# A change to a kernel

A Trainium2 kernel in raw Bass. Each change is traced through the code before it is run; then its result is given, and at the end why.

## The inputs

From the reference program:

~~~python
D_MODEL = 1024
BATCH = 1
SEQ = 256
DEPTH = 1
DEC_BATCH = 8
DEC_SEQ = 1
PAST_LEN = 2048
PAGE_SIZE = 128
RET_HEADS = 8
RET_DV = D_MODEL // RET_HEADS
RET_DK = RET_DV
RET_WIDTH = RET_HEADS * RET_DV
RET_CHUNK = 128
ROPE_BASE = 10000.0
RET_GN_EPS = 1e-5
RWKV_HEAD = 64
RWKV_HEADS = D_MODEL // RWKV_HEAD
RWKV_WIDTH = RWKV_HEADS * RWKV_HEAD
LORA_DECAY = max(32, int(round(D_MODEL ** 0.5 * 1.8 / 32)) * 32)
LORA_A = max(32, int(round(D_MODEL ** 0.5 * 1.8 / 32)) * 32)
LORA_G = max(32, int(round(D_MODEL ** 0.8 * 0.6 / 32)) * 32)
RWKV_GN_EPS = 64e-5
OFF_Q = 0
OFF_K = OFF_Q + RET_HEADS * RET_DK
OFF_V = OFF_K + RET_HEADS * RET_DK
OFF_GSW = OFF_V + RET_WIDTH
OFF_SHIFT = OFF_GSW + RET_WIDTH
N_SHIFT = 3 * RWKV_WIDTH + LORA_DECAY + LORA_A + LORA_G
OFF_GATE_A = OFF_SHIFT + N_SHIFT
OFF_GATE_B = OFF_GATE_A + D_MODEL
N_IN = OFF_GATE_B + D_MODEL
N_GROUPS = 4
EXPERTS_PER_GROUP = 8
N_EXPERTS = N_GROUPS * EXPERTS_PER_GROUP
TOP_K = 2
D_EXPERT = 256
~~~

The reference program's inputs, by name, type and shape:

~~~text
x_prompt: float32 [1, 256, 1024]
x_sample: float32 [8, 1, 1024]
state_ret: float32 [1, 8, 8, 128, 128]
state_rwkv: float32 [1, 8, 16, 64, 64]
state_shift: float32 [1, 8, 1024]
norm_mix: float32 [1, 1024]
w_in: float32 [1, 1024, 9504]
mu_shift: float32 [1, 3360]
ret_gn_w: float32 [1, 1024]
rwkv_w0: float32 [1, 1024]
rwkv_w2: float32 [1, 64, 1024]
rwkv_a0: float32 [1, 1024]
rwkv_a2: float32 [1, 64, 1024]
rwkv_g2: float32 [1, 160, 1024]
rwkv_k_k: float32 [1, 1024]
rwkv_k_a: float32 [1, 1024]
rwkv_r_k: float32 [1, 16, 64]
rwkv_lnx_w: float32 [1, 1024]
rwkv_lnx_b: float32 [1, 1024]
w_out: float32 [1, 1024, 1024]
norm_ffn: float32 [1, 1024]
router_group_w: float32 [1, 1024, 4]
router_group_b: float32 [1, 4]
router_expert_w: float32 [1, 1024, 32]
router_expert_b: float32 [1, 32]
expert_w_gate: float32 [1, 32, 1024, 256]
expert_w_up: float32 [1, 32, 1024, 256]
expert_w_down: float32 [1, 32, 256, 1024]
norm_final: float32 [1024]
~~~

## The kernel

This version passes the check below. Parts that the changes do not touch are left out, as marked.

~~~python
from contextlib import ExitStack
import numpy as np
import concourse.bass as bass
from concourse import mybir
ALU = mybir.AluOpType
ACT = mybir.ActivationFunctionType
F32 = mybir.dt.float32
F32R = mybir.dt.float32r
I32 = mybir.dt.int32
AX_X = mybir.AxisListType.X
P = 128
D = 1024
KT = D // P
TP = 256
TT = TP // P
B = 8
T = TP + B
TX = T + B
HEADS = 8
RH = 16
HD = 64
C = 64
NCH = TP // C
PAST = 2048
NG, EPG = 4, 8
NE = NG * EPG
DE = 256
SLOTS = 128
LORA = 64
LORA_G = 160
RMS_EPS, RET_EPS, RWKV_EPS = 1e-6, 1e-5, 64e-5
O_Q, O_K, O_V, O_GS = 0, D, 2 * D, 3 * D
O_SH = 4 * D
O_R, O_RK, O_RV = O_SH, O_SH + D, O_SH + 2 * D
O_LORA = O_SH + 3 * D
N_LORA = 2 * LORA + LORA_G
O_GA = O_LORA + N_LORA
O_GB = O_GA + D
N_IN = O_GB + D
SECTIONS = [O_RK, O_R, O_RV, O_Q, O_K, O_V, O_GS, O_GA, O_GB]
PAR = ["mu_r", "mu_k", "mu_v", "w0", "a0", "k_k", "k_a", "r_k", "lnx_w", "lnx_b", "gn_w"]
NPAR = len(PAR)
DERIVED = ["om_r", "om_k", "om_v", "w0h", "a0h", "om_ka"]
PX = {n: i for i, n in enumerate(PAR + DERIVED)}
NPX = len(PX)
LOGW_C = -0.5 * float(np.exp(-0.5))
def constants():
# ... lines 48 to 95 left out
    out["slot"] = np.tile(np.arange(SLOTS)[None, :], (P, 1)).astype(np.float64)
# ... lines 97 to 101 left out
class Semaphores:
    def __init__(self, nc):
        self.nc = nc
        self.named = {}
        self.stack = ExitStack()
    def __call__(self, name):
        if name not in self.named:
            self.named[name] = self.stack.enter_context(self.nc.semaphore(name))
        return self.named[name]
    def next_phase(self):
        handles = list(self.named.values())
        def clear(eng, share):
            for handle in handles[share::5]:
                eng.sem_clear(handle)
        with self.nc.Block() as block:
            @block.gpsimd
            def _(pool):
                clear(pool, 0)
            @block.vector
            def _(dve):
                clear(dve, 1)
            @block.scalar
            def _(act):
                clear(act, 2)
            @block.tensor
            def _(pe):
                clear(pe, 3)
            @block.sync
            def _(sp):
                clear(sp, 4)
        self.named = {}
        self.stack.close()
def hybrid_moe_step(nc, a, o, k):
    w_in = a["w_in"][0].rearrange("(k p) c -> p k c", p=P)
    with ExitStack() as top:
        keep = {}
        def alloc(ctx, table, name, shape, dt=F32):
            table[name] = ctx.enter_context(nc.sbuf_tensor(name, shape, dt))
            return table[name]
        sem = Semaphores(nc)
        psum = [top.enter_context(nc.psum_tensor(f"bank{n}", [P, 512], F32)) for n in range(8)]
# ... lines 143 to 149 left out
        eps = alloc(top, keep, "eps", [P, 4])
# ... lines 151 to 154 left out
def mixer_phase(nc, a, o, k, w_in, alloc, sem, psum, cst, keep):
    with ExitStack() as ctx:
        sb = {}
        def buf(name, shape):
            return alloc(ctx, sb, name, shape)
        for n in ("one64", "mean64", "mean128", "id64"):
            alloc(ctx, cst, "c_" + n, list(k[n].shape))
        ident, one64, mean64, mean128 = (cst["c_" + n] for n in ("ident", "one64", "mean64", "mean128"))
        gbc, eps = keep["gbc"], keep["eps"]
        merged = buf("merged", [P, KT, T])
        svec = buf("svec", [P, KT, 6, B])
        spost = buf("spost", [P, 3, KT, B])
# ... lines 167 to 174 left out
        NDEC = HEADS * (TP + P)
# ... lines 176 to 179 left out
        NV = 6 * B
# ... lines 181 to 204 left out
        def tok(name):
            return buf(name, [P, T])
# ... lines 207 to 214 left out
        mult, add, sub = ALU.mult, ALU.add, ALU.subtract
        def mm(pe, out, lhsT, rhs, start, stop, loose=False):
            return nc.tensor.matmul(out, lhsT, rhs, start=start, stop=stop, skip_group_check=loose)
        with nc.Block() as block:
# ... lines 219 to 250 left out
            def _(act):
                for n in ("ident", "one64", "mean64", "mean128", "tri", "ones", "slot", "id64"):
                    act.dma_start(cst["c_" + n][:], k[n]).then_inc(sem("ident_in" if n == "ident" else "const_in"), 16)
                act.wait_ge(sem("x_in"), 64)
# ... lines 255 to 259 left out
                act.wait_ge(sem("ms_ready"), 1)
                act.activation(stat[:, :, 2:3], stat[:, :, 1:2], ACT.Sqrt).then_inc(sem("rms_ready"), 1)
                for n, t in (("rope", rope), ("retdec", retdec), ("retcol", retcol[:]), ("mk", mk[:]), ("mlo", mlo[:]),
                             ("scanm", scanm[:]), ("diag8", diag8[:])):
# ... lines 264 to 278 left out
            def _(dve):
                nc.vector.memset(prow[:], 0.0).then_inc(sem("prow_zero"), 1)
                nc.vector.memset(stat[:], 1.0).then_inc(sem("stat_zero"), 1)
                nc.vector.memset(mpro[:], 0.0).then_inc(sem("mpro_zero"), 1)
                nc.vector.memset(eps[:, 0:1], RET_EPS)
                nc.vector.memset(eps[:, 1:2], RWKV_EPS)
                nc.vector.memset(eps[:, 2:3], RMS_EPS)
                nc.vector.memset(eps[:, 3:4], 0.0).then_inc(sem("eps_ready"), 1)
                dve.wait_ge(sem("sq_done"), 3)
                nc.vector.tensor_scalar(stat[:, :, 1:2], stat[:, :, 0:1], 1.0 / D, RMS_EPS, mult, add).then_inc(sem("ms_ready"), 1)
                dve.wait_ge(sem("rms_ready"), 1)
                nc.vector.reciprocal(stat[:, :, 3:4], stat[:, :, 2:3]).then_inc(sem("rstd_ready"), 1)
                dve.wait_ge(sem("rstd_ready"), 1)
                for t in range(TT):
# ... lines 293 to 338 left out
        pt = buf("pt", [P, NPX])
# ... lines 340 to 342 left out
        mshift = [buf(f"mshift{n}", [P, TX + 1]) for n in range(3)]
        r, kx, vx = tok("r"), tok("kx"), tok("vx")
        thw, tha, gg = tok("thw"), tok("tha"), tok("gg")
        kk0, kks, kkn = tok("kk0"), tok("kks"), tok("kkn")
        kk, ba, kmod, lp, lpx = tok("kk"), tok("ba"), tok("kmod"), tok("lp"), tok("lpx")
# ... lines 348 to 352 left out
        ta, tb = tok("ta"), tok("tb")
        sg, thg = tok("sg"), kks
        ga, gb = tok("ga"), tok("gb")
        a2 = buf("a2", [P, 4, P])
# ... lines 357 to 372 left out
        stp = buf("stp", [P, P])
        os_, osq, ors = ys, ysq, yrs
        oc = tok("oc")
        pj = [psum[0], psum[1]]
        M = psum[2:8]
        def v4(x):
            return x[:].rearrange("p (u c) -> p u c", u=4)
        def done(eng, name, i):
            eng.wait_ge(sem(name), i + 1)
        def past(eng, name, n):
            eng.wait_ge(sem(name), n)
        def settle(eng):
            eng.wait_ge(sem("mshift_zero"), 1)
        def last_pass(eng, name, i):
            if not (isinstance(i, int) and i == 0):
                eng.wait_ge(sem(name), i)
        def projected(eng, i, use):
            eng.wait_ge(sem("projected"), i * USES + (use + 1))
        emptied = ["k_mix", "w_tanh", "a_tanh", "r_mix", "v_mix", "kk_root", "q_rope", "k_rope", "g_copy", "bonus_sum",
                   "v_copy", "gs_silu", "ga_tanh", "gb_tanh"]
        U_RK, U_W, U_A, U_R, U_RV, U_KK, U_Q, U_K, U_G, U_BON, U_V, U_GS, U_GA, U_GB = range(14)
        USES = len(emptied)
        slot_of = {use: s for s, use in enumerate((U_RK, U_R, U_RV, U_Q, U_K, U_V, U_GS, U_GA, U_GB))}
        def bank_free(pe, i, use):
            if use >= 2:
                done(pe, emptied[use - 2], i)
            else:
                last_pass(pe, emptied[12 + use], i)
        def project(pe, i, use, half):
            n = slot_of[use]
            if half == 0:
                bank_free(pe, i, use)
                last_pass(pe, f"w_in{n}", 16 * i)
            width = TX if use in (U_RK, U_R, U_RV) else T
            for kk_ in range(half * KT // 2, (half + 1) * KT // 2):
                last = mm(pe, pj[use % 2][:, 0:width], wslot[n][:, kk_, :], xt[:, kk_, 0:width], kk_ == 0, kk_ == KT - 1)
            if half:
                last.then_inc(sem("projected"), 1)
        def pe_pass(pe, i, n, wst):
            front, back = i is not None, n is not None
            def meanwhile(kk_):
                if not front:
                    if kk_ == 0:
                        pe.wait_ge(sem("stok_ready"), 2)
                        pe.wait_ge(sem("ret_out"), KT)
                        pe.wait_ge(sem("wout_in"), 16 * KT)
                        pe.wait_ge(sem("prompt_merged"), KT - 1)
                    w_out_part(pe, 0, [kk_])
            if front:
                project(pe, i, U_RK, 0)
                project(pe, i, U_RK, 1)
            if back:
                past(pe, "abkr_ready", n)
                past(pe, "o_root", n)
                for t in range(TT):
                    for m, src in enumerate((ar[:, t, 0, :], bt[:, t * P:(t + 1) * P], kt[:, t * P:(t + 1) * P], vx[:, t * P:(t + 1) * P])):
                        last = nc.tensor.transpose(M[4 + t][:, m * P:(m + 1) * P], src, ident[:])
                    last.then_inc(sem("tok_mm"), 1)
                for t in range(TT):
                    for h in range(2):
                        u = 2 * t + h
                        hs = slice(HD * h, HD * h + HD)
                        cols = slice(t * P, (t + 1) * P)
                        mm(pe, M[u][:, 0:2 * P], bt[hs, cols], ar[hs, t].rearrange("p a b -> p (a b)"), True, True)
                        mm(pe, M[u][:, 2 * P:4 * P], kt[hs, cols], ar[hs, t].rearrange("p a b -> p (a b)"), True, True).then_inc(sem("prod"), 1)
                for h in range(2):
                    past(pe, f"tok_copy{h}", n)
                    for t in range(TT):
                        hs = slice(HD * h, HD * h + HD)
                        last = mm(pe, M[4 + h][:, t * P:(t + 1) * P], ar[hs, t, 0, :], bt[hs, t * P:(t + 1) * P], True, True)
                    last.then_inc(sem("prod"), 1)
# ... lines 444 to 464 left out
            if front:
                project(pe, i, U_RV, 0)
            if back:
                past(pe, "a2_copy", n)
# ... lines 469 to 477 left out
            if front:
                project(pe, i, U_RV, 1)
            if back:
                past(pe, "at4_copy", n)
# ... lines 482 to 514 left out
            def horner(src, bank, ready):
                past(pe, ready, n)
                for u in range(4):
                    last = mm(pe, v4(bank)[:, u, :], nt[:, u, :], src[:, u, :], True, True)
                last.then_inc(sem("horner_mm"), 1)
# ... lines 520 to 607 left out
            if front:
# ... lines 609 to 615 left out
                done(pe, "vdiag_ready", i)
                vflat = vdiag[:].rearrange("b c d -> b (c d)")
                mm(pe, M[0][:, :], ks8[:, 0, :], vflat[:, 0:512], True, True)
                mm(pe, M[3][:, :], ks8[:, 0, :], vflat[:, 512:1024], True, True).then_inc(sem("kv_mm"), 1)
                project(pe, i, U_GB, 0)
                done(pe, "snew_ready", i)
                for b in range(B):
                    last = mm(pe, M[5][:, TP + b:TP + b + 1], snew[:, b, :], qr[:, TP + b:TP + b + 1], False, True, True)
                last.then_inc(sem("o_mm"), 1)
                project(pe, i, U_GB, 1)
                done(pe, "o_copy", i)
                mm(pe, M[0][:, 0:T], mean128[:], os_[:], True, True).then_inc(sem("omean_mm"), 1)
                done(pe, "o_sq", i)
                mm(pe, M[3][:, 0:T], mean128[:], osq[:], True, True).then_inc(sem("ovar_mm"), 1)
        wst = {"w": buf("wst_w", [P, P]), "ga": buf("wst_ga", [P, P]), "gb": buf("wst_gb", [LORA_G - P, P])}
        def act_pass(act, i, n):
            A = nc.scalar
            front, back = i is not None, n is not None
            def shifted(m, nm, use):
                projected(act, i, use)
                A.activation(mshift[m][:, 1:TX + 1], pj[use % 2][:, 0:TX], ACT.Copy, scale=pt[:, PX["mu_" + nm]:PX["mu_" + nm] + 1]).then_inc(sem(f"mu_{nm}"), 1)
            if front:
                ci = bass.ts(i, P)
                last_pass(act, "g_copy", i)
                A.copy(wst["w"][:], lowa[:, ci])
                A.copy(wst["ga"][:], g2a[:, ci])
                A.copy(wst["gb"][:], g2b[:, ci]).then_inc(sem("stage_lora"), 1)
                done(act, "pt_ready", i)
                shifted(1, "k", U_RK)
            if back:
                for t in range(TT):
                    act.wait_ge(sem("tok_mm"), n * TT + (t + 1 - TT))
                    A.copy(rhs[:, 2 * t:2 * t + 2, 0, :], M[4 + t][:, 0:P].rearrange("p (h c) -> p h c", h=2))
                    A.copy(tmk[:, t], M[4 + t][:, P:4 * P].rearrange("p (n c) -> p n c", n=3)).then_inc(sem(f"tok_copy{t}"), 1)
            if front:
                done(act, "kk0_ready", i)
                A.activation(kks[:], kk0[:], ACT.Square).then_inc(sem("kk_sq"), 1)
                projected(act, i, U_W)
                A.activation(thw[:], pj[1][:, 0:T], ACT.Tanh, scale=0.5, bias=pt[:, PX["w0h"]:PX["w0h"] + 1]).then_inc(sem("w_tanh"), 1)
                projected(act, i, U_A)
                A.activation(tha[:], pj[0][:, 0:T], ACT.Tanh, scale=0.5, bias=pt[:, PX["a0h"]:PX["a0h"] + 1]).then_inc(sem("a_tanh"), 1)
                shifted(0, "r", U_R)
            if back:
# ... lines 659 to 668 left out
            if front:
                shifted(2, "v", U_RV)
            if back:
                past(act, "a8_mm", n)
                A.copy(a8[:], v4(M[5])).then_inc(sem("a8_copy"), 1)
            if front:
                projected(act, i, U_KK)
                A.activation(kkn[:], pj[1][:, 0:T], ACT.Sqrt).then_inc(sem("kk_root"), 1)
                done(act, "lp_ready", i)
                A.activation(ep[:], lp[:], ACT.Exp)
# ... lines 679 to 684 left out
            if front:
                projected(act, i, U_G)
                A.copy(gg[:], pj[0][:, 0:T]).then_inc(sem("g_copy"), 1)
                projected(act, i, U_V)
                A.copy(vr[:], pj[0][:, 0:T]).then_inc(sem("v_copy"), 1)
# ... lines 690 to 708 left out
            if back:
                past(act, "yvar_mm", n)
                A.activation(yrs[:, 0:TP], M[2][:, 0:TP], ACT.Sqrt, bias=eps[:, 1:2]).then_inc(sem("y_root"), 1)
            if front:
                done(act, "stp_mm", i)
                last_pass(act, "stp_sent", i * 16)
                A.copy(stp[:], M[4][:, 0:P]).then_inc(sem("stp_ready"), 1)
                done(act, "o_mm", i)
                A.copy(os_[:], M[5][:, 0:T]).then_inc(sem("o_copy"), 1)
                projected(act, i, U_GB)
                A.activation(gb[:], pj[1][:, 0:T], ACT.Tanh, scale=0.5).then_inc(sem("gb_tanh"), 1)
                done(act, "oc_ready", i)
                A.activation(osq[:], oc[:], ACT.Square).then_inc(sem("o_sq"), 1)
                done(act, "ovar_mm", i)
                A.activation(ors[:], M[3][:, 0:T], ACT.Sqrt, bias=eps[:, 0:1]).then_inc(sem("o_root"), 1)
        def dve_pass(dve, i, n):
            V = nc.vector
            front, back = i is not None, n is not None
            c2 = "p (t c) -> p t c"
            def par(nm):
                return pt[:, PX[nm]:PX[nm] + 1]
            def self_wait(name):
                done(dve, name, i)
            def mix(m, nm, dst, use):
                done(dve, f"mu_{nm}", i)
                bank = pj[use % 2]
                V.scalar_tensor_tensor(out=dst[:, 0:TP], in0=bank[:, 0:TP], scalar=par("om_" + nm), in1=mshift[m][:, 0:TP], op0=mult, op1=add)
                V.scalar_tensor_tensor(out=dst[:, TP:T], in0=bank[:, TP:T], scalar=par("om_" + nm), in1=mshift[m][:, T + 1:TX + 1],
                                       op0=mult, op1=add).then_inc(sem(f"{nm}_mix"), 1)
            def rotary(nm, use, tabs, dst):
                projected(dve, i, use)
                bank = pj[use % 2]
                hf = P // 2
                V.tensor_tensor(ta[:], bank[:, 0:T], rope[:, tabs[0], :], mult)
                V.tensor_tensor(tb[0:hf, :], bank[hf:P, 0:T], rope[hf:P, tabs[1], :], mult)
                V.tensor_tensor(tb[hf:P, :], bank[0:hf, 0:T], rope[0:hf, tabs[1], :], mult).then_inc(sem("rotary_part"), 1)
                dve.wait_ge(sem("rotary_part"), i * 2 + (1 if nm == "q" else 2))
                V.tensor_tensor(dst[:], ta[:], tb[:], add).then_inc(sem(f"{nm}_rope"), 1)
            if front:
                V.tensor_copy(pt[:], parc[:, :, bass.ds(i, 1)].rearrange("p n o -> p (n o)"))
                V.tensor_copy(dcol[:], retcol[:, bass.ds(i, 1), :].rearrange("p o n -> p (o n)")).then_inc(sem("pt_ready"), 1)
                self_wait("pt_ready")
                mix(1, "k", kx, U_RK)
                self_wait("k_mix")
                V.tensor_scalar(kk0[:], kx[:], par("k_k"), None, mult).then_inc(sem("kk0_ready"), 1)
            if back:
                for u in range(4):
                    dve.wait_ge(sem("prod"), n * 6 + (u - 5))
                    last = V.tensor_tensor(pr[:, u], v4(M[u]), mk[:], mult)
                last.then_inc(sem("masked"), 1)
                for h in range(2):
                    dve.wait_ge(sem("prod"), n * 6 + (h - 1))
                    src = M[4 + h][:, 0:TP].rearrange("p (t c) -> p t c", t=TT)
                    for m in range(2):
                        last = V.tensor_tensor(la[:, h::2, m, :], src, mlo[:, m:m + 1, :].broadcast_to([P, TT, P]), mult)
                last.then_inc(sem("l_masked"), 1)
                past(dve, "masked", n)
                V.tensor_tensor(at2w[:, :, 1, :], pr[:, :, 0, :], ident[:].unsqueeze(1).broadcast_to([P, 4, P]), add).then_inc(sem("w0_ready"), 1)
            if front:
# ... lines 768 to 774 left out
            if front:
                mix(0, "r", r, U_R)
                self_wait("lw_ready")
                V.tensor_tensor_scan(lp[:], scanm[:], thw[:], 0.0, mult, add).then_inc(sem("lp_ready"), 1)
                self_wait("a_ready")
                V.tensor_scalar(kmod[:], tha[:], par("k_a"), par("om_ka"), mult, add).then_inc(sem("km_part"), 1)
            if back:
                past(dve, "w0_ready", n)
                past(dve, "at4_copy", n)
                for half in range(2):
                    us = slice(2 * half, 2 * half + 2)
                    last = V.tensor_tensor(at4w[:, us, 1, :], M[2 + half][:].rearrange("p (u a c) -> p u a c", u=2, a=2)[:, :, 1, :], at2w[:, us, 1, :], add)
                last.then_inc(sem("w1_ready"), 1)
            if front:
                self_wait("km_part")
                V.tensor_tensor(kmod[:], kmod[:], kx[:], mult).then_inc(sem("kmod_ready"), 1)
                self_wait("lp_ready")
                V.tensor_tensor(lpx[:], lp[:], thw[:], sub).then_inc(sem("lpx_ready"), 1)
            if back:
                past(dve, "w2_mm", n)
                past(dve, "w1_ready", n)
                V.tensor_tensor(w2s, v4(M[1]), at4w[:, :, 1, :], add).then_inc(sem("w2_ready"), 1)
            if front:
                mix(2, "v", vx, U_RV)
                self_wait("kmod_ready")
                self_wait("r_mix")
                V.scalar_tensor_tensor(out=rkk[:], in0=r[:], scalar=par("r_k"), in1=kmod[:], op0=mult, op1=mult).then_inc(sem("rkk_ready"), 1)
            if back:
                past(dve, "w3_mm", n)
                past(dve, "w2_ready", n)
                V.tensor_tensor(w3, v4(M[2]), w2s, add).then_inc(sem("w3_ready"), 1)
            if front:
                done(dve, "kk_root", i)
                V.tensor_scalar(kkn[:], kkn[:], 1e-12, None, ALU.max).then_inc(sem("kk_step"), 1)
                dve.wait_ge(sem("kk_step"), i * 3 + 1)
                V.reciprocal(kkn[:], kkn[:]).then_inc(sem("kk_step"), 1)
            if back:
                past(dve, "x0_mm", n)
# ... lines 813 to 833 left out
            if front:
                projected(dve, i, U_BON)
                self_wait("v_mix")
                V.tensor_tensor(bonus[:], pj[U_BON % 2][:, 0:T], vx[:], mult).then_inc(sem("bonus_sum"), 1)
            if back:
                past(dve, "q_mm", n)
# ... lines 840 to 863 left out
            if front:
                done(dve, "sc_mm", i)
                V.tensor_tensor(sc[:], M[4][:, 0:TP + P], retdec[:, bass.ds(i, 1), :].rearrange("p o n -> p (o n)"), mult).then_inc(sem("sc_ready"), 1)
            if back:
                past(dve, "ymean_mm", n)
                V.tensor_tensor(yc[:, 0:TP], ys[:, 0:TP], M[1][:, 0:TP], sub).then_inc(sem("yc_ready"), 1)
            if front:
# ... lines 871 to 875 left out
                done(dve, "gs_tanh", i)
                V.scalar_tensor_tensor(out=sg[:], in0=thg[:], scalar=1.0, in1=pj[U_GS % 2][:, 0:T], op0=add, op1=mult).then_inc(sem("gs_silu"), 1)
            if back:
                past(dve, "y_root", n)
                V.reciprocal(yrs[:, 0:TP], yrs[:, 0:TP]).then_inc(sem("y_inv"), 1)
            if front:
                dve.wait_ge(sem("sin_in"), 16 * (i + 1))
                last_pass(dve, "snew_sent", 16 * i)
                done(dve, "kv_mm", i)
                for half, bank in enumerate((M[0], M[3])):
                    bs = slice(4 * half, 4 * half + 4)
                    last = V.scalar_tensor_tensor(out=snew[:, bs, :], in0=sin_[:, bs, :], scalar=dcol[:, 2:3], in1=v4(bank), op0=mult, op1=add)
                last.then_inc(sem("snew_ready"), 1)
                for m, src in enumerate((r, ep, kmod, vx, kk, ba)):
                    V.tensor_copy(svec[:, bass.ds(i, 1), m, :].rearrange("p o b -> p (o b)"), src[:, TP:T]).then_inc(sem("svec_part"), 1)
            if back:
                past(dve, "y_inv", n)
# ... lines 893 to 897 left out
                dve.wait_ge(sem("y_step"), n * 3)
                tile = merged[:, bass.ds(n - 1, 1), 0:TP].rearrange("p o t -> p (o t)")
                V.tensor_tensor(tile, tile, yc[:, 0:TP], add).then_inc(sem("prompt_merged"), 1)
            if front:
# ... lines 902 to 906 left out
                V.tensor_scalar(gb[:], gb[:], 0.5, 0.5, mult, add).then_inc(sem("gates_ready"), 1)
                self_wait("gates_ready")
                self_wait("gs_silu")
                V.scalar_tensor_tensor(out=sg[:], in0=sg[:], scalar=par("gn_w"), in1=ga[:], op0=mult, op1=mult)
                V.tensor_tensor(gg[:], gg[:], gb[:], mult).then_inc(sem("rgate_ready"), 1)
                done(dve, "omean_mm", i)
                V.tensor_tensor(oc[:], os_[:], M[0][:, 0:T], sub).then_inc(sem("oc_ready"), 1)
                self_wait("rgate_ready")
                self_wait("bonus_sum")
                V.tensor_scalar(ygate[:], gg[:, 0:TP], par("lnx_w"), None, mult)
                V.scalar_tensor_tensor(out=ybias[:], in0=bonus[:, 0:TP], scalar=par("lnx_b"), in1=gg[:, 0:TP], op0=add, op1=mult)
                V.tensor_copy(spost[:, 0, bass.ds(i, 1), :].rearrange("p o b -> p (o b)"), bonus[:, TP:T])
                V.tensor_copy(spost[:, 1, bass.ds(i, 1), :].rearrange("p o b -> p (o b)"), gg[:, TP:T])
                done(dve, "o_root", i)
                V.reciprocal(ors[:], ors[:]).then_inc(sem("o_inv"), 1)
                self_wait("o_inv")
                V.tensor_tensor(oc[:], oc[:], ors[:], mult).then_inc(sem("on"), 1)
                self_wait("on")
                V.tensor_tensor(merged[:, bass.ds(i, 1), 0:TP].rearrange("p o t -> p (o t)"), oc[:, 0:TP], sg[:, 0:TP], mult)
                V.tensor_tensor(spost[:, 2, bass.ds(i, 1), :].rearrange("p o b -> p (o b)"), oc[:, TP:T], sg[:, TP:T], mult).then_inc(sem("ret_out"), 1)
        def sp_pass(sp, i):
            if not isinstance(i, int):
                for use, s in slot_of.items():
                    settle(sp)
                    past(sp, emptied[use], i)
                    sp.dma_start(wslot[s], w_in[:, :, bass.ds(i * P + SECTIONS[s], P)]).then_inc(sem(f"w_in{s}"), 16)
            last_pass(sp, "snew_ready", i)
            sp.dma_start(sin_, a["state_ret"][0].rearrange("b h k v -> k h b v")[:, bass.ds(i, 1), :, :].rearrange("k o b v -> k (o b) v")).then_inc(sem("sin_in"), 16)
        def out_pass(eng, i, n):
            if n is not None:
                settle(eng)
                past(eng, "zt_copy", n)
                eng.dma_start(o["rwkv_p"][0, 0].rearrange("h v k -> v h k")[:, bass.ds(n * 2 - 2, 2), :], zout[:]).then_inc(sem("zout_sent"), 16)
                eng.wait_ge(sem("zout_sent"), 16 * n)
                eng.sem_inc(sem("zout_free"), 1)
            if i is not None:
                settle(eng)
                done(eng, "stp_ready", i)
                eng.dma_start(o["ret_p"][0, 0][bass.ds(i, 1)].rearrange("o k v -> (o k) v"), stp[:]).then_inc(sem("stp_sent"), 16)
                settle(eng)
                done(eng, "snew_ready", i)
                eng.dma_start(o["ret_s"][0].rearrange("b h k v -> k h b v")[:, bass.ds(i, 1), :, :].rearrange("k o b v -> k (o b) v"), snew).then_inc(sem("snew_sent"), 16)
        scr_vec = nc.dram_tensor("scr_vec", [NV, D], F32, kind="Internal").ap()
        scr_y = nc.dram_tensor("scr_y", [P, HD], F32, kind="Internal").ap()
        SIZE = [P, P, B]
        def w_out_part(pe, tt, kks):
            rows = slice(0, SIZE[tt])
            for kk_ in kks:
                for hf in range(2):
                    last = mm(pe, psum[2 * tt + hf][rows, :], merged[:, kk_, tt * P:tt * P + SIZE[tt]], wall[:, kk_, hf * 512:(hf + 1) * 512],
                              kk_ == 0, kk_ == KT - 1, True)
            return last
# ... lines 959 to 983 left out
        def pe_samples_in(pe):
            pe.wait_ge(sem("svec_part"), 6 * KT)
            pe.wait_ge(sem("gb_tanh"), KT)
            for kk_ in range(KT):
                last = nc.tensor.transpose(psum[kk_ // 4][0:NV, (kk_ % 4) * P:(kk_ % 4 + 1) * P], svec[:, kk_].rearrange("p v b -> p (v b)"), ident[:])
                if kk_ % 4 == 3:
                    last.then_inc(sem("sv_mm"), 1)
# ... lines 991 to 1004 left out
        def act_samples_in(act):
            act.wait_ge(sem("sv_mm"), 1)
            projected(act, KT - 1, U_GB)
            nc.scalar.copy(stok[:, 0:512], psum[0][0:NV, :]).then_inc(sem("stok_ready"), 1)
        def act_tail(act):
# ... lines 1010 to 1013 left out
            act.wait_ge(sem("syvar"), 1)
            nc.scalar.activation(syr.rearrange("p k b -> p (k b)"), psum[6][:, 0:KT * B], ACT.Sqrt, bias=eps[:, 1:2]).then_inc(sem("syroot"), 1)
            act.wait_ge(sem("wout_in"), 16 * KT)
            act.wait_ge(sem("projected"), KT * USES)
# ... lines 1018 to 1022 left out
            act.wait_ge(sem("x1_sq"), TT)
            nc.scalar.activation(keep["xstat"][:, 0:TT, 1:2], keep["xstat"][:, 0:TT, 0:1], ACT.Sqrt, scale=1.0 / D, bias=eps[:, 2:3]).then_inc(sem("x1_root"), 1)
        def key(m):
            return vec[:, m, :].unsqueeze(1).broadcast_to([P, HD, HD])
        def value(v):
            return v.unsqueeze(2).broadcast_to([P, HD, HD])
        def pool_tail(pool):
            pool.wait_ge(sem("st_in"), 16)
            pool.wait_ge(sem("vec_in"), 16)
            pool.wait_ge(sem("ret_out"), KT)
            nc.gpsimd.tensor_tensor(prod, st, key(4), mult).then_inc(sem("skk_ready"), 1)
        def dve_samples_in(dve):
            dve.wait_ge(sem("sv_mm"), 2)
            nc.vector.tensor_copy(stok[:, 512:1024], psum[1][0:NV, :]).then_inc(sem("stok_ready"), 1)
        def dve_tail(dve):
            V = nc.vector
            step = [0]
            def then(ins):
                step[0] += 1
                ins.then_inc(sem("sample_step"), 1)
                dve.wait_ge(sem("sample_step"), step[0])
# ... lines 1044 to 1063 left out
            dve.wait_ge(sem("syroot"), 1)
            then(V.reciprocal(syr, syr))
            then(V.tensor_tensor(syc, syc, syr, mult))
            def chan(m):
                return parc[:, PX[m], :].unsqueeze(2).broadcast_to([P, KT, B])
            then(V.tensor_tensor(syc, syc, chan("lnx_w"), mult))
            then(V.tensor_tensor(syc, syc, chan("lnx_b"), add))
            then(V.tensor_tensor(syc, syc, spost[:, 0], add))
            then(V.tensor_tensor(syc, syc, spost[:, 1], mult))
            V.tensor_tensor(merged[:, :, TP:T], syc, spost[:, 2], add).then_inc(sem("merged_all"), 1)
            stat = keep["xstat"]
            dve.wait_ge(sem("x1_root"), 1)
            then(V.reciprocal(stat[:, 0:TT, 2:3], stat[:, 0:TT, 1:2]))
            for tt in range(TT):
                V.scalar_tensor_tensor(out=keep["xn"][:, tt, :], in0=keep["x"][:, tt, :], scalar=stat[:, tt, 2:3], in1=gbc[:],
# ... lines 1079 to 1081 left out
            def _(sp):
                sp_pass(sp, 0)
                with sp.Fori(1, KT) as i:
                    sp_pass(sp, i)
                sp_tail(sp)
# ... lines 1087 to 1101 left out
            def _(act):
                act_pass(act, 0, None)
                with act.Fori(1, KT) as i:
                    act_pass(act, i, i)
                act_samples_in(act)
                act_pass(act, None, KT)
                act_tail(act)
            @block.vector
            def _(dve):
                dve.wait_ge(sem("mshift_zero"), 1)
                dve_pass(dve, 0, None)
                with dve.Fori(1, KT) as i:
                    dve_pass(dve, i, i)
                dve_samples_in(dve)
                dve_pass(dve, None, KT)
                dve_tail(dve)
            @block.tensor
            def _(pe):
                pe_pass(pe, 0, None, wst)
                with pe.Fori(1, KT) as i:
                    pe_pass(pe, i, i, wst)
                pe_samples_in(pe)
                pe_pass(pe, None, KT, wst)
                pe_tail(pe)
def moe_phase(nc, a, o, k, alloc, sem, psum, cst, keep):
    mult, add, sub = ALU.mult, ALU.add, ALU.subtract
    SIZE = [P, P, B]
    with ExitStack() as ctx:
        sb = {}
        def buf(name, shape, dt=F32):
            return alloc(ctx, sb, name, shape, dt)
        ident, tri, ones, slot = (cst["c_" + n] for n in ("ident", "tri", "ones", "slot"))
        x, xn, stat, gbc, eps = keep["x"], keep["xn"], keep["xstat"], keep["gbc"], keep["eps"]
        PIECE = KT * DE
        RING = 6
# ... lines 1137 to 1139 left out
        FIRST_LATE = 4
# ... lines 1141 to 1159 left out
        G = buf("G", [P, 3, SLOTS])
        GT = buf("GT", [SLOTS, 3 * P], F32R)
# ... lines 1162 to 1168 left out
        MB = [psum[4], psum[5]]
        YB = [psum[6], psum[7]]
        HT = [psum[2], psum[3]]
        def rows(tt):
            return slice(0, SIZE[tt])
        def cols(tt):
            return slice(tt * P, tt * P + SIZE[tt])
        with nc.Block() as block:
            GU0, D0 = EPG, EPG // 2
            def settle(eng):
                eng.wait_ge(sem("rounds_ready"), 1)
# ... lines 1180 to 1229 left out
            def pair_turn(n, e):
                return n * (EPG // 2) + e // 2
# ... lines 1232 to 1234 left out
                def loose(out, lhsT, rhs, start, stop):
                    return nc.tensor.matmul(out, lhsT, rhs, start=start, stop=stop, skip_group_check=True)
# ... lines 1237 to 1258 left out
                def gather(n, ahead):
                    pe.wait_ge(sem("G_ready"), ahead)
                    for kk in range(KT):
                        for tt in range(3):
                            last = mm(psum[kk // 4][:, (kk % 4) * SLOTS:(kk % 4 + 1) * SLOTS], xn[rows(tt), tt, kk * P:(kk + 1) * P],
                                      G[rows(tt), tt, :], start=(tt == 0), stop=(tt == 2))
                    last.then_inc(sem("xg_mm"), 1)
                def round_start(rnd):
                    gather(0, rnd * (NG + 1) + 1)
                def group_pre(g, n):
                    for tt in range(3):
                        mm(HT[1][:, 0:EPG], G[rows(tt), tt, :], cg[rows(tt), tt, :], start=(tt == 0), stop=(tt == 2))
                    for tt in range(3):
                        last = nc.tensor.transpose(HT[0][:, cols(tt)], G[rows(tt), tt, :], ident[rows(tt), rows(tt)])
                    last.then_inc(sem("gt_mm"), 1)
# ... lines 1274 to 1289 left out
                def turn_h(n, e):
                    p = e % 2
                    pe.wait_ge(sem(f"h_full{p}"), pair_turn(n, e) + 2)
                    for f in range(DE // P):
                        last = nc.tensor.transpose(HT[p][:, f * SLOTS:(f + 1) * SLOTS], hx[p][:, f * P:(f + 1) * P], ident[:])
                    last.then_inc(sem(f"ht_mm{p}"), 1)
                def down(n, e):
                    p = e % 2
                    pe.wait_ge(sem(f"h_ready{p}"), pair_turn(n, e) + 1)
                    pe.wait_ge(sem(f"lo_d{p}"), pair_turn(n, e) + (1 + D0))
                    pe.wait_ge(sem(f"lo_dp{p}"), pair_turn(n, e) + (1 + D0))
                    for f in range(DE // P):
                        for m, (w, v) in enumerate(((hi_d, hh), (hi_d, hl), (lo_d, hh))):
                            for hf in range(2):
                                at = f * D + hf * 512
                                last = loose(YB[hf][:, :], v[p][:, f, :], w[p][:, at:at + 512], e == 0 and f == 0 and m == 0,
                                             e == EPG - 1 and f == DE // P - 1 and m == 2)
                    last.then_inc(sem(f"down_mm{p}"), 1)
                def experts(n, ahead, following):
                    for e in range(EPG):
                        gate_up(n, e, 0, ahead)
                        if e:
                            turn_h(n, e - 1)
                        gate_up(n, e, 1, ahead)
                        if e:
                            down(n, e - 1)
                    turn_h(n, EPG - 1)
                    gather(n, ahead)
                    down(n, EPG - 1)
# ... lines 1319 to 1333 left out
            def _(pool):
                for s in range(2):
                    pool.sem_inc(sem(f"lo_dp{s}"), D0)
                def experts(n, ahead, following):
                    for e in range(EPG):
                        p, k_ = e % 2, (3 * e + 2) % RING
                        pool.wait_ge(sem(f"hi_d_done{p}"), pair_turn(n, e) + 1)
                        nc.gpsimd.tensor_tensor(lo_d[p][:, D:], ring[:, k_ * PIECE + D:(k_ + 1) * PIECE], hi_d[p][:, D:].bitcast(F32), sub).then_inc(sem(f"lo_dp{p}"), 1)
                loop(pool, lambda g, n: None, experts, lambda g, n: None)
            @block.scalar
            def _(act):
                A = nc.scalar
                act.wait_ge(sem("x1_ready"), 1)
                A.activation(junk[0:B, :], x[0:B, 2, :], ACT.Square, accum_out=stat[0:B, 2, 0:1]).then_inc(sem("x1_sq"), 1)
                act.wait_ge(sem("x1_sq"), 1)
                A.activation(stat[0:B, 2, 1:2], stat[0:B, 2, 0:1], ACT.Sqrt, scale=1.0 / D, bias=eps[0:B, 2:3]).then_inc(sem("x1_root"), 1)
                for kk in range(0, KT, 2):
                    act.wait_ge(sem("xnt_mm"), kk + 1)
# ... lines 1352 to 1358 left out
                def piece(n, e, m):
                    j = 3 * e + m
                    act.wait_ge(sem(f"piece_in{j % RING}"), 16 * (n * (3 * EPG // RING) + (j // RING + 1)))
                    return ring[:, (j % RING) * PIECE:(j % RING + 1) * PIECE]
                def high_gu(n, e):
                    p = e % 2
                    act.wait_ge(sem(f"gu_mm{p}"), pair_turn(n, e) + 1)
                    for m in range(2):
                        A.copy(hi_gu[p][:, m * PIECE:(m + 1) * PIECE], piece(n, e, m)).then_inc(sem(f"hi_gu_done{p}"), 1)
                def high_d(n, e):
                    p = e % 2
                    act.wait_ge(sem(f"down_mm{p}"), pair_turn(n, e) + 1)
                    A.copy(hi_d[p][:], piece(n, e, 2)).then_inc(sem(f"hi_d_done{p}"), 1)
                def gate(n, e):
                    p = e % 2
                    act.wait_ge(sem(f"gu_mm{p}"), pair_turn(n, e) + 2)
                    act.wait_ge(sem(f"h_full{p}"), pair_turn(n, e) + 1)
                    A.activation(th[p][:], MB[p][:, 0:DE], ACT.Tanh, scale=0.5).then_inc(sem(f"th_ready{p}"), 1)
                def high_h(n, e):
                    p = e % 2
                    act.wait_ge(sem(f"down_mm{p}"), pair_turn(n, e) + 1)
                    act.wait_ge(sem(f"ht_mm{p}"), pair_turn(n, e) + 1)
                    A.copy(hh[p][:], HT[p][:, 0:2 * SLOTS].rearrange("p (f s) -> p f s", f=2)).then_inc(sem(f"hh_ready{p}"), 1)
                def high_x(ahead):
                    act.wait_ge(sem("xg_mm"), ahead)
                    for hf in range(2):
                        A.copy(xgh[:, 4 * hf:4 * hf + 4, :], psum[hf][:].rearrange("p (k s) -> p k s", k=4)).then_inc(sem("xg_high"), 1)
                def round_start(rnd):
                    high_x(rnd * (NG + 1) + 1)
                def group_pre(g, n):
                    high_gu(n, 0)
                    act.wait_ge(sem("gt_mm"), n + 1)
                    A.copy(GT[:, 0:T], HT[0][:, 0:T]).then_inc(sem("gt_copy"), 1)
                    high_d(n, 0)
                    high_gu(n, 1)
                def experts(n, ahead, following):
                    for e in range(EPG):
                        gate(n, e)
                        if e + 1 < EPG:
                            high_d(n, e + 1)
                        high_h(n, e)
                        if e + 2 < EPG:
                            high_gu(n, e + 2)
                    high_x(ahead)
                def group_post(n, ahead):
                    act.wait_ge(sem("down_mm1"), (n + 1) * (EPG // 2) + 1)
                    for hf in range(2):
                        A.copy(yth[:, hf * 512:(hf + 1) * 512], YB[hf][:, :]).then_inc(sem("yt_high"), 1)
                loop(act, group_pre, experts, group_post, round_start)
                act.wait_ge(sem("moe_done"), 1)
                for tt in range(3):
                    A.activation(junk[rows(tt), :], x[rows(tt), tt, :], ACT.Square, accum_out=stat[rows(tt), tt, 0:1]).then_inc(sem("x2_sq"), 1)
                    act.wait_ge(sem("x2_sq"), tt + 1)
                    A.activation(stat[rows(tt), tt, 1:2], stat[rows(tt), tt, 0:1], ACT.Sqrt, scale=1.0 / D, bias=eps[rows(tt), 2:3]).then_inc(sem("x2_root"), 1)
            @block.vector
            def _(dve):
                V = nc.vector
                step = [0]
                def then(ins):
                    step[0] += 1
                    ins.then_inc(sem("router_step"), 1)
                    dve.wait_ge(sem("router_step"), step[0])
# ... lines 1421 to 1497 left out
                def one_hot(g, ahead):
                    V.tensor_copy(pcol[:, 0:2], pos[:, 0:2, bass.ds(g, 1)].rearrange("p t o -> p (t o)"))
                    V.tensor_copy(pcol[0:B, 2:3], pos[0:B, 2, bass.ds(g, 1)])
                    V.tensor_copy(mcol[:], gmask[:, :, bass.ds(g, 1)].rearrange("p t o -> p (t o)"))
                    V.tensor_copy(cg[:], comb[:, :, bass.ds(g, 1), :].rearrange("p t o e -> p t (o e)")).then_inc(sem("cols_ready"), 1)
                    dve.wait_ge(sem("cols_ready"), ahead)
                    for tt in range(3):
                        last = V.tensor_scalar(G[rows(tt), tt, :], slot[rows(tt), :], pcol[rows(tt), tt:tt + 1], mcol[rows(tt), tt:tt + 1], ALU.is_equal, mult)
                    last.then_inc(sem("G_ready"), 1)
                def low_x(ahead):
                    for hf in range(2):
                        dve.wait_ge(sem("xg_high"), 2 * ahead + (hf - 1))
                        hk = slice(4 * hf, 4 * hf + 4)
                        V.tensor_tensor(xgl[:, hk, :], psum[hf][:].rearrange("p (k s) -> p k s", k=4), xgh[:, hk, :].bitcast(F32), sub).then_inc(sem("xg_low"), 1)
                def round_start(rnd):
                    one_hot(0, rnd * (NG + 1) + 1)
                    low_x(rnd * (NG + 1) + 1)
                def group_pre(g, n):
                    low_gu(n, 0)
                    dve.wait_ge(sem("gt_mm"), n + 1)
                    V.tensor_scalar(cslot[:], HT[1][:, 0:EPG], 0.5, None, mult).then_inc(sem("cslot_ready"), 1)
                    low_d(n, 0)
                    low_gu(n, 1)
# ... lines 1521 to 1539 left out
                def low_gu(n, e):
                    p = e % 2
                    for m in range(2):
                        k_ = (3 * e + m) % RING
                        at = slice(m * PIECE, (m + 1) * PIECE)
                        dve.wait_ge(sem(f"hi_gu_done{p}"), pair_turn(n, e) * 2 + (m + 1))
                        V.tensor_tensor(lo_gu[p][:, at], ring[:, k_ * PIECE:(k_ + 1) * PIECE], hi_gu[p][:, at].bitcast(F32), sub).then_inc(sem(f"lo_gu{p}"), 1)
                def low_d(n, e):
                    p, k_ = e % 2, (3 * e + 2) % RING
                    dve.wait_ge(sem(f"hi_d_done{p}"), pair_turn(n, e) + 1)
                    V.tensor_tensor(lo_d[p][:, 0:D], ring[:, k_ * PIECE:k_ * PIECE + D], hi_d[p][:, 0:D].bitcast(F32), sub).then_inc(sem(f"lo_d{p}"), 1)
                def group_post(n, ahead):
                    for hf in range(2):
                        hc = slice(hf * 512, (hf + 1) * 512)
                        dve.wait_ge(sem("yt_high"), 2 * n + (hf + 1))
                        V.tensor_tensor(ytl[:, hc], YB[hf][:, :], yth[:, hc].bitcast(F32), sub).then_inc(sem("yt_low"), 1)
                    for tt in range(3):
                        for hf in range(2):
                            hc = slice(hf * 512, (hf + 1) * 512)
                            dve.wait_ge(sem("scat_mm"), n * 6 + 2 * tt + hf + 1)
                            last = V.tensor_tensor(x[rows(tt), tt, hc], x[rows(tt), tt, hc], psum[2 + (2 * tt + hf) % 4][rows(tt), :], add)
                            last.then_inc(sem("scat_add"), 1)
                def round_end(rnd):
                    for tt in range(3):
                        last = V.tensor_scalar(pos[rows(tt), tt, :], pos[rows(tt), tt, :], -float(SLOTS), None, add)
                    last.then_inc(sem("pos_shifted"), 1)
                    settle(dve)
                    dve.wait_ge(sem("pos_shifted"), rnd + 1)
# ... lines 1568 to 1570 left out
                for tt in range(3):
                    dve.wait_ge(sem("x2_root"), tt + 1)
                    V.reciprocal(stat[rows(tt), tt, 2:3], stat[rows(tt), tt, 1:2]).then_inc(sem("x2_inv"), 1)
                    dve.wait_ge(sem("x2_inv"), tt + 1)
                    V.scalar_tensor_tensor(out=xn[rows(tt), tt, :], in0=x[rows(tt), tt, :], scalar=stat[rows(tt), tt, 2:3],
                                           in1=gfin[rows(tt), :], op0=mult, op1=mult).then_inc(sem("y_final"), 1)
_INS = ['x_prompt', 'x_sample', 'state_ret', 'state_rwkv', 'state_shift', 'norm_mix', 'w_in', 'mu_shift', 'ret_gn_w',
# ... lines 1578 to 1580 left out
_OUTS = [("y_p", (1, TP, D)), ("y_s", (B, 1, D)), ("ret_p", (1, 1, HEADS, P, P)), ("rwkv_p", (1, 1, RH, HD, HD)),
         ("shift_p", (1, 1, D)), ("ret_s", (1, B, HEADS, P, P)), ("rwkv_s", (1, B, RH, HD, HD)), ("shift_s", (1, B, D))]
def kernel(**inputs):
# ... lines 1584 to 1589 left out
    for name in _INS:
        arr = _np.ascontiguousarray(inputs[name])
        arrays[f"in_{name}_dram"] = arr
        args[name] = nc.dram_tensor(f"in_{name}_dram", arr.shape, _mybir.dt.from_np(arr.dtype), kind="ExternalInput").ap()
    for name, arr in constants().items():
        arrays[f"const_{name}_dram"] = arr
        consts[name] = nc.dram_tensor(f"const_{name}_dram", arr.shape, _mybir.dt.from_np(arr.dtype), kind="ExternalInput").ap()
    for name, shape in _OUTS:
        outs[name] = nc.dram_tensor(f"out_{name}_dram", shape, _mybir.dt.float32, kind="ExternalOutput").ap()
# ... lines 1599 to 1602 left out
~~~

## The check

Each version is built for the chip and then run in the instruction-level simulator with its race detector on. The run must end, and the outputs must be finite and agree with the reference within bounds. A version can fail by a data race, a semaphore race, a deadlock, NaN or inf, wrong values, a read of memory that it has not written, or a refusal by the build. The simulator fills memory that was never written with NaN and refuses most reads of bytes that still belong to an earlier tile.

## Change 1, to the kernel above

~~~diff
--- before.py
+++ after.py
@@ -422,12 +422,14 @@
                 project(pe, i, U_RK, 0)
                 project(pe, i, U_RK, 1)
             if back:
+                past(pe, "o_sq", n)
+                mm(pe, M[3][:, 0:T], mean128[:], osq[:], True, True).then_inc(sem("ovar_mm"), 1)
                 past(pe, "abkr_ready", n)
-                past(pe, "o_root", n)
                 for t in range(TT):
                     for m, src in enumerate((ar[:, t, 0, :], bt[:, t * P:(t + 1) * P], kt[:, t * P:(t + 1) * P], vx[:, t * P:(t + 1) * P])):
                         last = nc.tensor.transpose(M[4 + t][:, m * P:(m + 1) * P], src, ident[:])
                     last.then_inc(sem("tok_mm"), 1)
+                past(pe, "o_root", n)
                 for t in range(TT):
                     for h in range(2):
                         u = 2 * t + h
@@ -625,8 +627,6 @@
                 project(pe, i, U_GB, 1)
                 done(pe, "o_copy", i)
                 mm(pe, M[0][:, 0:T], mean128[:], os_[:], True, True).then_inc(sem("omean_mm"), 1)
-                done(pe, "o_sq", i)
-                mm(pe, M[3][:, 0:T], mean128[:], osq[:], True, True).then_inc(sem("ovar_mm"), 1)
         wst = {"w": buf("wst_w", [P, P]), "ga": buf("wst_ga", [P, P]), "gb": buf("wst_gb", [LORA_G - P, P])}
         def act_pass(act, i, n):
             A = nc.scalar
@@ -643,6 +643,8 @@
                 done(act, "pt_ready", i)
                 shifted(1, "k", U_RK)
             if back:
+                past(act, "ovar_mm", n)
+                A.activation(ors[:], M[3][:, 0:T], ACT.Sqrt, bias=eps[:, 0:1]).then_inc(sem("o_root"), 1)
                 for t in range(TT):
                     act.wait_ge(sem("tok_mm"), n * TT + (t + 1 - TT))
                     A.copy(rhs[:, 2 * t:2 * t + 2, 0, :], M[4 + t][:, 0:P].rearrange("p (h c) -> p h c", h=2))
@@ -719,8 +721,6 @@
                 A.activation(gb[:], pj[1][:, 0:T], ACT.Tanh, scale=0.5).then_inc(sem("gb_tanh"), 1)
                 done(act, "oc_ready", i)
                 A.activation(osq[:], oc[:], ACT.Square).then_inc(sem("o_sq"), 1)
-                done(act, "ovar_mm", i)
-                A.activation(ors[:], M[3][:, 0:T], ACT.Sqrt, bias=eps[:, 0:1]).then_inc(sem("o_root"), 1)
         def dve_pass(dve, i, n):
             V = nc.vector
             front, back = i is not None, n is not None
@@ -745,6 +745,7 @@
                 dve.wait_ge(sem("rotary_part"), i * 2 + (1 if nm == "q" else 2))
                 V.tensor_tensor(dst[:], ta[:], tb[:], add).then_inc(sem(f"{nm}_rope"), 1)
             if front:
+                last_pass(dve, "front_end", i)
                 V.tensor_copy(pt[:], parc[:, :, bass.ds(i, 1)].rearrange("p n o -> p (n o)"))
                 V.tensor_copy(dcol[:], retcol[:, bass.ds(i, 1), :].rearrange("p o n -> p (o n)")).then_inc(sem("pt_ready"), 1)
                 self_wait("pt_ready")
@@ -752,6 +753,13 @@
                 self_wait("k_mix")
                 V.tensor_scalar(kk0[:], kx[:], par("k_k"), None, mult).then_inc(sem("kk0_ready"), 1)
             if back:
+                past(dve, "o_root", n)
+                V.reciprocal(ors[:], ors[:]).then_inc(sem("o_inv"), 1)
+                past(dve, "o_inv", n)
+                V.tensor_tensor(oc[:], oc[:], ors[:], mult).then_inc(sem("on"), 1)
+                past(dve, "on", n)
+                V.tensor_tensor(merged[:, bass.ds(n - 1, 1), 0:TP].rearrange("p o t -> p (o t)"), oc[:, 0:TP], sg[:, 0:TP], mult)
+                V.tensor_tensor(spost[:, 2, bass.ds(n - 1, 1), :].rearrange("p o b -> p (o b)"), oc[:, TP:T], sg[:, TP:T], mult).then_inc(sem("ret_out"), 1)
                 for u in range(4):
                     dve.wait_ge(sem("prod"), n * 6 + (u - 5))
                     last = V.tensor_tensor(pr[:, u], v4(M[u]), mk[:], mult)
@@ -790,12 +798,13 @@
                 V.tensor_tensor(kmod[:], kmod[:], kx[:], mult).then_inc(sem("kmod_ready"), 1)
                 self_wait("lp_ready")
                 V.tensor_tensor(lpx[:], lp[:], thw[:], sub).then_inc(sem("lpx_ready"), 1)
+            if front:
+                mix(2, "v", vx, U_RV)
             if back:
                 past(dve, "w2_mm", n)
                 past(dve, "w1_ready", n)
                 V.tensor_tensor(w2s, v4(M[1]), at4w[:, :, 1, :], add).then_inc(sem("w2_ready"), 1)
             if front:
-                mix(2, "v", vx, U_RV)
                 self_wait("kmod_ready")
                 self_wait("r_mix")
                 V.scalar_tensor_tensor(out=rkk[:], in0=r[:], scalar=par("r_k"), in1=kmod[:], op0=mult, op1=mult).then_inc(sem("rkk_ready"), 1)
@@ -916,14 +925,7 @@
                 V.tensor_scalar(ygate[:], gg[:, 0:TP], par("lnx_w"), None, mult)
                 V.scalar_tensor_tensor(out=ybias[:], in0=bonus[:, 0:TP], scalar=par("lnx_b"), in1=gg[:, 0:TP], op0=add, op1=mult)
                 V.tensor_copy(spost[:, 0, bass.ds(i, 1), :].rearrange("p o b -> p (o b)"), bonus[:, TP:T])
-                V.tensor_copy(spost[:, 1, bass.ds(i, 1), :].rearrange("p o b -> p (o b)"), gg[:, TP:T])
-                done(dve, "o_root", i)
-                V.reciprocal(ors[:], ors[:]).then_inc(sem("o_inv"), 1)
-                self_wait("o_inv")
-                V.tensor_tensor(oc[:], oc[:], ors[:], mult).then_inc(sem("on"), 1)
-                self_wait("on")
-                V.tensor_tensor(merged[:, bass.ds(i, 1), 0:TP].rearrange("p o t -> p (o t)"), oc[:, 0:TP], sg[:, 0:TP], mult)
-                V.tensor_tensor(spost[:, 2, bass.ds(i, 1), :].rearrange("p o b -> p (o b)"), oc[:, TP:T], sg[:, TP:T], mult).then_inc(sem("ret_out"), 1)
+                V.tensor_copy(spost[:, 1, bass.ds(i, 1), :].rearrange("p o b -> p (o b)"), gg[:, TP:T]).then_inc(sem("front_end"), 1)
         def sp_pass(sp, i):
             if not isinstance(i, int):
                 for use, s in slot_of.items():
~~~

### Trace

1. The hunks, in order.
- H1 (PE, head of back): `ovar_mm` matmul into M[3] from `osq` added after `past(pe,"o_sq",n)`. The `o_root` wait moves from before the transposes (M[4], M[5]) to before the products (M[0..3]).
- H2 (PE, end of front): the `o_sq` wait and `ovar_mm` matmul removed.
- H3 (ACT, head of back): `ovar_mm` wait and the Sqrt M[3] → `ors` added; increments `o_root`.
- H4 (ACT, end of front): the same removed.
- H5 (DVE, head of front): `last_pass(dve,"front_end",i)` before the writes of `pt`, `dcol`.
- H6 (DVE, head of back): reciprocal of `ors`, `oc*ors`, writes of `merged[:, n-1, 0:TP]` and `spost[:,2,n-1]`; increments `o_inv`, `on`, `ret_out`.
- H7, H8 (DVE): `mix(2,"v",vx,U_RV)` moves ahead of the `w2_mm` block; it reads pj[0] and `mshift[2]` and writes `vx`.
- H9 (DVE, end of front): the normalisation tail removed; the `spost[:,1]` copy increments `front_end`.

2. Counts. The passes are (0, None), (i, i) for i = 1..7, and (None, 8). `o_sq` reaches i+1 in front i, so back n finds n: n=1 needs 1, n=4 needs 4, n=8 needs 8. `ovar_mm`, `o_root`, `o_inv`, `on`, `ret_out` rise once per back, reach n in back n, and end at 8 = KT. Index n-1 runs 0..7, the head just finished. The counts agree.

3. Is there a cycle in the steady passes? PE back n waits `o_sq` ≥ n, from ACT's last instruction of pass n-1. ACT's Sqrt follows `shifted(1,"k")`, which needs `pt_ready` and the RK projection; PE issues that projection before its back block. PE's `o_root` wait is met by that Sqrt. `abkr_ready` ≥ n comes from pass n-1. `front_end` ≥ i is DVE's own last instruction of pass i-1. No printed cycle.

4. Is there a cycle in the last pass? `meanwhile(0)` waits `ret_out` ≥ 8, now raised in DVE pass (None, 8). That needs `o_root` 8, then `ovar_mm` 8, which is PE's first back instruction, ahead of any `meanwhile` call (call sites left out). `pool_tail` waits `ret_out` ≥ 8 and is only delayed.

5. Bank M[3]. The earlier reader is DVE's `snew` update of pass n-1, which increments `snew_ready`; PE waited `done(pe,"snew_ready",i)` in that pass. After the variance matmul, ACT reads M[3] and raises `o_root`. `past(pe,"o_root",n)` stands before the product into M[3] (u=3). Both sides are held.

6. Banks M[4], M[5], which lost the `o_root` wait ahead of the transposes. ACT's last reads in pass n-1 are `A.copy(stp[:], M[4]...)` and `A.copy(os_[:], M[5]...)`. PE waited `done(pe,"o_copy",i)` directly, and now waits `o_sq` ≥ n, a later ACT instruction. The Trainium skill page "PSUM — Partial Sum Buffer" gives the ScalarE queue as strict FIFO; the old guard `o_root` was a later ACT instruction of the same kind. DVE's `sc` read of M[4] precedes `oc_ready`, which `o_sq` waits on. Covered.

7. Bank M[0]. DVE reads it in the `oc` subtraction (`oc_ready`). ACT waits `oc_ready` before `o_sq`, which PE waits on at the head of back n, so the product into M[0] comes later.

8. The aliases `os_, osq, ors = ys, ysq, yrs`.
- `yrs` in pass n-1: ACT's `y_root` Sqrt, DVE's `y_inv` reciprocal, the left-out y steps up to `prompt_merged`. These precede `oc_ready` on DVE, and the chain `oc_ready` → `o_sq` → `ovar_mm` → new Sqrt puts the write of `ors` after them.
- In pass n, DVE reads `ors` in `oc*ors`; ACT later rewrites `yrs` after `yvar_mm` ≥ n. That matmul depends on `yc_ready`, a later DVE instruction, and DVE itself waited `past(dve,"on",n)`. Ordered.
- `osq` is read by PE at the head of back n; the writer of `ysq` in back n is left out. ACT waited `ovar_mm` ≥ n at its own head, and DVE learns it through `o_root`, so either engine is held.

9. `oc` and `sg`. `oc` is written at `oc_ready`; H6 reads it after `o_root`, whose chain includes `oc_ready`. Is `sg` complete? The pair `scalar_tensor_tensor(out=sg...)`, `tensor_tensor(gg...)` raises `rgate_ready`, and `self_wait("rgate_ready")` stays in the front of pass n-1. The rewrites of `sg` (`gs_silu`) and `oc` in pass n come after the H6 reads with DVE self-waits on later instructions between them, `past(dve,"masked",n)` among them. `thg` aliases `kks`, not `sg`. Operands are SBUF fp32 from partition 0, shapes [128,264], [128,256] and [128,8].

10. `merged[:, n-1, 0:TP]`. H6 writes it, and the `prompt_merged` add reads it later in the same pass. The Trainium skill page "VectorE: DVE Perf Modes" warns that a same-engine read-after-write needs a semaphore. `past(dve,"masked",n)` waits on a DVE instruction issued after the write, and `y_step` ≥ 3n is waited just before the add. `w_out_part(pe,0,[0])` waits `ret_out` 8 and `prompt_merged` 7; the wait for tile 7 is in left-out lines and `prompt_merged` itself has not moved.

11. Waits removed with H9: `done(dve,"o_root",i)`, `o_inv`, `on`. The self-waits also separated the readers of `pt` (`par("lnx_w")`, `par("lnx_b")`) from the next pass's write of `pt`. `front_end` replaces them: pass 1 waits 1, pass 7 waits 7, pass 0 skips. In pass (None, 8) H5 does not run; `ygate` and `ybias` are read there after self-waits `o_inv` and `on` on later instructions. `spost[:,2,7]` is read in `dve_tail` after the `then` waits.

12. Who leaned on `ret_out` ≥ 8 as the end of front 7? `meanwhile` and `pool_tail`; the count now arrives later, in an instruction that still follows all of front 7, so they are guarded no less. `pe_samples_in` uses `svec_part` and `gb_tanh`, unchanged. A wait on `ret_out` or `o_root` inside the loop in left-out lines cannot be checked.

13. The moved `mix(2,"v")`. It writes `vx`, which PE transposes in back n for head n-1. Is the write after the transposes? DVE has already waited `prod` ≥ 6n in this pass. The products follow the transposes on PE, and the Trainium skill page "TensorE: Matmul & The Clock Gate" states that matmuls complete in program order. Closed. Can it hang? It waits `mu_v`, which needs the second half of the RV projection, with `bank_free` on `a_tanh`. PE issues that half before `past(pe,"at4_copy",n)`. `w1_ready` is still raised ahead of the mix, and `w2_ready` comes after it. ACT's `shifted(2,"v")` stands before `a8_copy`, after back block 659–668. If that block ends at `at4_copy`, PE reaches the projection without `w2_ready`, since W2 follows at4. No printed line makes `mu_v` depend on `w2_ready`. Bank pj[0]: ACT's read ends at `mu_v` before DVE reads.

14. Weighing. No printed line gives a fault. The riskiest new access is the early write of `ors` over `yrs` together with the read of M[3], closed by `past(act,"ovar_mm",n)` and `past(pe,"o_root",n)`. What remains possible is a race or hang through left-out lines that leaned on the old position of `o_root` or `ret_out`. The forecast is a pass.

Verdict before the run: it passes the check (chance of passing: 72 in 100).

### Result

The version passed the check.

## Why change 1 passed

A near version failed with a data race:

~~~text
RaceCondition: Single-core race (core 0)
WRITE(pt) without proper synchronization with prior op READ(pt) which is DVE instruction #83, but this WRITE is only synchronized with DVE instructions through #81.
Prior Instruction I-804 : DVE TensorScalarPtr wait:S[bonus_sum]>=1 out=[dt.float32@ygate_set:[[256, 128], [1, 256]]] in=[dt.float32@gg_set:[[264, 128], [1, 256]], dt.float32@pt_set+8:[[17, 128], [1, 1]]] op0=AluOpType.mult reverse0=False op1=AluOpType.bypass reverse1=False apply_transpose=False is_tensor_scalar_addr=False is_scalar_tensor_tensor=False is_tensor_tensor_scan=False negate_second_output=False 
[cut]
~~~

From that version to this one:

~~~diff
--- before.py
+++ after.py
@@ -746,4 +746,5 @@
                 V.tensor_tensor(dst[:], ta[:], tb[:], add).then_inc(sem(f"{nm}_rope"), 1)
             if front:
+                last_pass(dve, "front_end", i)
                 V.tensor_copy(pt[:], parc[:, :, bass.ds(i, 1)].rearrange("p n o -> p (n o)"))
                 V.tensor_copy(dcol[:], retcol[:, bass.ds(i, 1), :].rearrange("p o n -> p (o n)")).then_inc(sem("pt_ready"), 1)
@@ -925,5 +926,5 @@
                 V.scalar_tensor_tensor(out=ybias[:], in0=bonus[:, 0:TP], scalar=par("lnx_b"), in1=gg[:, 0:TP], op0=add, op1=mult)
                 V.tensor_copy(spost[:, 0, bass.ds(i, 1), :].rearrange("p o b -> p (o b)"), bonus[:, TP:T])
-                V.tensor_copy(spost[:, 1, bass.ds(i, 1), :].rearrange("p o b -> p (o b)"), gg[:, TP:T])
+                V.tensor_copy(spost[:, 1, bass.ds(i, 1), :].rearrange("p o b -> p (o b)"), gg[:, TP:T]).then_inc(sem("front_end"), 1)
         def sp_pass(sp, i):
             if not isinstance(i, int):
~~~

The weakest place was `pt`. The end of each DVE front reads it through `par("lnx_w")` and `par("lnx_b")`, and the next pass overwrites it with `V.tensor_copy(pt[:], parc[...])`. Before the change, `self_wait("o_inv")` and `self_wait("on")` stood between the two; the change moved those waits behind the copy.

The near version had no replacement. Its message names I-804, which writes `ygate` and reads `pt_set+8` with row 17: `lnx_w` is index 8, and `NPX` = 11 + 6 = 17. `S[bonus_sum]>=1` places it in pass 0. The writer is cut from the message; it is likely the `pt` copy of pass 1. Cover ends at #81, two before the read at #83, likely the `rgate_ready` instruction, with the `oc` subtraction between.

The passing version raises `front_end` on the `spost[:, 1]` copy, issued after both reads, and `last_pass(dve, "front_end", i)` holds the `pt` copy until the count reaches i (1 to 7).

The deciding rule comes from the message: on VectorE a write needs a wait or an explicit drain covering an earlier read of the same bytes, even when both are on that one engine. The Trainium skill page "VectorE: DVE Perf Modes" measures only same-engine read-after-write and says one intervening op removes that hazard; it does not state the write-after-read case, so the checker asks for more than the page. Behaviour on the chip: not run.

The trace in hindsight. The forecast was right. Step 11 decided it: it listed the removed `o_inv` and `on` waits, named the `pt` readers they had covered, and counted `front_end` correctly. Step 14 ranked `ors` and M[3] as riskiest, while the near version's run shows the race on `pt`. Left-out lines carried step 4 (`meanwhile` call sites), step 8 (`yvar_mm` following `yc_ready`, the writer of `ysq`), step 10 (tile 7), step 11 (the `ygate` and `ybias` reads) and step 13 (what precedes `shifted(2, "v", U_RV)`). The pass settles, for the simulator only, the doubts of steps 12 to 14: no hang and no race came through hidden waits.

To carry over. When the tail of an engine's loop pass moves into the next pass, list the self-waits that move with it. For each buffer rewritten at the head of the pass, such as `pt`, check that a wait still covers its last reader on the same engine.
